# A change to a kernel

A Trainium2 kernel in raw Bass. Each change is traced through the code before it is run; then its result is given, and at the end why.

## The inputs

From the reference program:

~~~python
D_MODEL = 2048
BATCH = 1
SEQ = 256
DEPTH = 1
CHUNK = 64
Q_BLOCK = 128
ROPE_THETA = 10000.0
EPS = 1e-6
MIX_WIDTH = D_MODEL
HEAD_DIM = 128
A_WIDTH = MIX_WIDTH // 2
B_WIDTH = MIX_WIDTH - A_WIDTH
A_HEADS = A_WIDTH // HEAD_DIM
B_HEADS = B_WIDTH // HEAD_DIM
IDX_HEADS = 16
IDX_DIM = 64
TOPK_MAX = 256
SPLITS = (A_WIDTH, A_WIDTH, A_WIDTH, A_WIDTH, IDX_HEADS * IDX_DIM, IDX_DIM, IDX_HEADS,
          B_WIDTH, B_WIDTH, B_WIDTH, B_WIDTH)
N_IN = sum(SPLITS)
GRID_W = 64
N_Q_HEADS = 8
N_KV_HEADS = 2
Q_PER_KV = N_Q_HEADS // N_KV_HEADS
ATTN_W = N_Q_HEADS * HEAD_DIM
KV_W = N_KV_HEADS * HEAD_DIM
HYENA_W = D_MODEL - ATTN_W
HYENA_GROUPS = 8
HYENA_ORDER = 2
SHORT_TAPS = 3
FILTER_EMB = 33
FILTER_HIDDEN = 64
DECAY_TARGET = 1e-2
FAST_DECAY_PCT = 0.3
SLOW_DECAY_PCT = 1.5
IN_W = (HYENA_ORDER + 1) * HYENA_W + ATTN_W + 2 * KV_W + 2 * D_MODEL
D_FF = -(-8 * D_MODEL // (3 * 256)) * 256
_drawn_inputs = setup_inputs
def setup_inputs(seed=0):
    out = dict(first_inputs(seed))
    for name, value in second_inputs(seed + 1).items():
        if name != "x":
            out[name + "_2"] = value
    return out
def setup_inputs(seed=0):
    import zlib
    import numpy as np
    out = dict(_drawn_inputs(seed))
    spreads = {}
    factors = {'ada_b': 3.035,
     'norm_g': 7.099,
     'q_norm_g': 8.0,
     'k_norm_g': 8.0,
     'idx_k_norm_g': 8.0,
     'hgrn_lb_logits': 8.0,
     'hgrn_norm_g': 26.101,
     'b_gate_2': 64.0,
     'hy_conv_b_2': 51.432,
     'flt_b1_2': 64.0,
     'flt_b2_2': 64.0,
     'flt_b3_2': 64.0,
     'flt_freq_2': 64.0,
     'q_norm_g_2': 46.018,
     'k_norm_g_2': 37.933,
     'mix_norm_g_2': 3.631,
     'flt_w1_2': 8.0,
     'flt_w2_2': 8.0,
     'flt_w3_2': 8.0,
     'flt_w4_2': 8.0,
     'ffn_norm_g_2': 8.0}
    for name, (base, spread) in spreads.items():
        noise = np.random.default_rng([zlib.crc32(name.encode()), seed]).standard_normal(out[name].shape)
        drawn = base * np.exp(spread * noise) if base else spread * noise
        out[name] = jnp.asarray(drawn.astype(out[name].dtype))
    for name, factor in factors.items():
        out[name] = (out[name] * factor).astype(out[name].dtype)
    return out
~~~

## The kernel

This version passes the check below. Parts that the changes do not touch are left out, as marked.

~~~python
import math
from contextlib import ExitStack
import numpy as np
import concourse.bass as bass
from concourse import mybir
from concourse.alu_op_type import AluOpType as ALU
F32 = mybir.dt.float32
F32R = mybir.dt.float32r
I32 = mybir.dt.int32
ACT = mybir.ActivationFunctionType
AX = mybir.AxisListType
P = 128
SEQ = 256
TT = SEQ // P
D = 2048
KT = D // P
# ... lines 17 to 21 left out
IDX_H, IDX_D = 16, 64
# ... lines 23 to 29 left out
HY = 1024
# ... lines 31 to 58 left out
C_NORM, C_MIX, C_FFN, C_CW, C_CB, C_HB, C_AB = 0, KT, 2 * KT, 3 * KT, P, P + 24, P + 32
# ... lines 60 to 75 left out
LEAD = 3
STREAMS = ("v", "x1", "x0")
# ... lines 78 to 83 left out
STREAM_AT = ((10, 12, 18, 20), (26, 28, 34, 36), (42, 44, 50, 52))
# ... lines 85 to 111 left out
    def part(self, j, n=0):
# ... lines 113 to 118 left out
    def step(self, part, share=1e9):
# ... lines 120 to 132 left out
def build(nc, a, out):
    Gemm.chunks = Gemm.groups_before = 0
    ctx = ExitStack()
    with ctx:
# ... lines 137 to 151 left out
        cols = sb("cols", [P, 2 * P])
# ... lines 153 to 174 left out
        xtmp = sb("xtmp", [P, 4, SEQ])
# ... lines 176 to 235 left out
        lb, lb_tmp = proj[:, :, I_Q:I_Q + A_W], xtmp[:].rearrange("p a n -> p (a n)")
# ... lines 237 to 250 left out
        sn_filter = xtmp[:].rearrange("p a n -> p (a n)")[:, 0:5 * P].rearrange("p (a n) -> p a n", a=5)
# ... lines 252 to 255 left out
        proj2 = sb("proj2", [P, TT, N_IN2], F32, st)
# ... lines 257 to 268 left out
        decay = proj2[:, :, B_G:B_G + HY]
        kc_f, ks_f = (proj2[:, :, B_G + (2 + q) * HY:B_G + (3 + q) * HY] for q in range(2))
        z_tok = proj2[:, :, 0:HY]
        x0T = [proj2[:, c // 4, HY + (c % 4) * SEQ:HY + (c % 4) * SEQ + SEQ] for c in range(8)]
        q2T, k2T, v2 = (proj2[:, :, c:] for c in (B_Q, B_K, B_V))
        w4 = gate
        dft_t = gate[:, 0:2 * TT * SEQ].rearrange("p (a t n) -> p a t n", a=2, t=TT)
        merged = proj2[:, :, 0:D]
        y_t = [proj2[:, c // 4, D + (c % 4) * SEQ:D + (c % 4) * SEQ + SEQ] for c in range(8)]
# ... lines 278 to 292 left out
        v_chain, a_chain = sem("v_chain"), sem("a_chain")
# ... lines 294 to 309 left out
        def later(parts):
            return [p + LEAD for p in parts]
# ... lines 312 to 352 left out
        def multiply_group(pe, gm, j, stat, before=None, beside=None):
# ... lines 354 to 357 left out
            for n in range(gm.parts):
# ... lines 359 to 364 left out
                for i in range(HT):
                    k = HT * n + i
                    x_hi, x_lo = stat(k, j)
                    for t in range(TT):
                        tok = slice(t * P, t * P + P)
                        for q, (l, r) in enumerate(((x_hi, hi), (x_hi, lo), (x_lo, hi))):
# ... lines 371 to 375 left out
        def multiply(pe, gm, stat, before=None, beside=None):
# ... lines 377 to 379 left out
        used = {"v": sem("used_v"), "a": sem("used_a")}
        units, count = {}, {"v": 0, "a": 0}
        order = []
        seen = {"v": 0, "a": 0}
        def bank(pe, key, reader):
            u = len(order)
            if u >= len(pm):
                r, n = order[u - len(pm)]
                pe.wait_ge(used[r], n)
            count[reader] += 1
            order.append((reader, count[reader]))
            assert key not in units, key
            units[key] = (u, reader, count[reader])
            return pm[u % len(pm)]
        def content(eng, key, reader=None):
            u, r, n = units[key]
            if reader is not None:
                assert r == reader and seen[r] == n - 1, (key, r, n, seen)
                seen[r] = n
            eng.wait_ge(filled, u + 1)
            return pm[u % len(pm)]
        signals = {}
        def sig(name):
            if name not in signals:
                signals[name] = sem(name)
            return signals[name]
# ... lines 406 to 427 left out
        def _(pe):
            def mm(o, l, r, start=True, stop=True, **kw):
                return nc.tensor.matmul(o, l, r, start=start, stop=stop, **kw)
            def drained(key):
                _, r, n = units[key]
                pe.wait_ge(used[r], n)
            def turn_unit(name, src, u):
                b = bank(pe, (name, u), "v")
                for k in (2 * u, 2 * u + 1):
                    for t in range(TT):
                        i = nc.tensor.transpose(b[:, ((k % 2) * TT + t) * P:((k % 2) * TT + t + 1) * P],
                                                src[:, t, k * P:k * P + P], ident[:])
                i.then_inc(filled, 1)
            def turn_rows(name, src, k_tiles):
                for u in range(k_tiles // 2):
                    turn_unit(name, src, u)
            def turning(parts):
                todo = [(name, src, u) for name, src, k_tiles in parts for u in range(k_tiles // 2)]
# ... lines 446 to 481 left out
            def turn_heads_unit(name, src, u, reader):
                b = bank(pe, (name, u), reader)
                for h in (2 * u, 2 * u + 1):
                    for t in range(TT):
                        o = ((h % 2) * TT + t) * P
                        i = nc.tensor.transpose(b[:, o:o + P], src[:, t, h * HD:h * HD + HD], ident[:])
                i.then_inc(filled, 1)
            def recurrence():
# ... lines 490 to 497 left out
                for q, (n, t) in enumerate(((0, 0), (0, 1), (1, 0), (1, 1))):
# ... lines 499 to 511 left out
            def turn_scaled(n):
                for x, (name, src) in enumerate((("qa", qa), ("ka", ka), ("qb", proj[:, :, R_Q:R_Q + A_W]))):
                    for u in (2 * n, 2 * n + 1):
                        yield TURN_AT[n] + x
                        pe.wait_ge(sig("scaled"), 8 * (n + 1))
                        turn_heads_unit(name, src, u, "a")
# ... lines 518 to 573 left out
            def attend_beside():
                for x, (name, c0) in enumerate((("q", A_Q), ("k", A_K))):
# ... lines 576 to 609 left out
            def block_one():
# ... lines 611 to 613 left out
                for u, p in enumerate(MIX_PARTS):
# ... lines 615 to 617 left out
            def rows_turned(name, src, at, ready):
                for u, p in enumerate(at):
                    yield p
                    ready(u)
                    turn_unit(name, src, u)
# ... lines 623 to 629 left out
            def i2(p):
                return g_i2.part(0) + p
            def filter_spectrum():
                for n in range(2):
                    yield i2(LAYER_AT[n])
                    pe.wait_ge(sig(f"sin{n + 1}"), 1)
                    mm(bank(pe, ("layer", n), "v")[:, 0:P], w23[:, n], h3T[:]).then_inc(filled, 1)
                for i in range(4 * TT):
                    yield i2(TAPS_AT + i // 2)
# ... lines 639 to 644 left out
                yield i2(NORM_AT)
# ... lines 646 to 651 left out
                for i in range(8):
                    yield i2(SPEC_AT + i)
# ... lines 654 to 662 left out
            def hyena():
                for x, name in enumerate(STREAMS):
                    for u, p in enumerate(STREAM_AT[x]):
                        yield i2(p)
                        evacuated(pe, g_i2, 2 * x + u // 2)
                        turn_unit(name, proj2[:, :, PLACE_I2[2 * x]:], u)
                for t in range(TT):
                    yield i2(Z_AT + t)
                    pe.wait_ge(sig("z_ready"), 1)
                    for u in range(2):
                        b = bank(pe, ("z", t, u), "a")
                        for c in range(4):
                            m = nc.tensor.transpose(b[:, c * P:c * P + P], y_t[4 * u + c][:, t * P:t * P + P], ident[:])
                        m.then_inc(filled, 1)
                for i in range(8):
                    yield i2(ZSPEC_AT + i)
# ... lines 679 to 685 left out
                for c in range(8):
                    yield i2(CONV_AT + c)
# ... lines 688 to 692 left out
                    for j, src in ((0, kc_f), (1, ks_f)):
                        for m_ in range(TT):
                            m = mm(b[:, 0:SEQ], src[:, m_, c * P:c * P + P], dft_t[:, j, m_], start=(q == 0), stop=(q == 3))
                            q += 1
                    m.then_inc(filled, 1)
            def attend_second():
                for u in range(NH // 2 + 1):
                    yield i2(QK2_AT + u // 2 if u < NH // 2 else QK2_AT + 3)
# ... lines 701 to 710 left out
                for i in range(n + 6):
                    yield i2(AT2_AT + i)
# ... lines 713 to 732 left out
                for u in range(NH // 2):
                    yield i2(YA_AT + u)
# ... lines 735 to 765 left out
            pe.sem_inc(sig("act_used"), 2)
# ... lines 767 to 780 left out
        def _(dve):
            v = nc.vector
            links = [0]
            def link(ins):
                links[0] += 1
                ins.then_inc(v_chain, 1)
                dve.wait_ge(v_chain, links[0])
            def drained(key):
                _, r, n = units[key]
                dve.wait_ge(used[r], n)
            def turned_by(key):
                dve.wait_ge(filled, units[key][0] + 1)
# ... lines 793 to 826 left out
            def halves_of(name, k_tiles, k0, scale=None, shift=None):
                def lows_of(u):
                    for k in (2 * u, 2 * u + 1):
                        dve.wait_ge(sig("x_hi"), turned[0] + k + 1)
                        i = v.tensor_tensor(h_lo[:, k0 + k], xtmp[:, k % 4], h_hi[:, k0 + k].bitcast(F32), ALU.subtract)
                        i.then_inc(*((used["v"], 1) if k % 2 else (sig("lo_step"), 1)))
# ... lines 833 to 835 left out
                for u in range(n + 1):
                    if u < n:
                        b = content(dve, (name, u))
                        for k in (2 * u, 2 * u + 1):
# ... lines 840 to 842 left out
                            src = b[:, (k % 2) * SEQ:(k % 2) * SEQ + SEQ]
                            if scale is None:
                                i = v.tensor_copy(xtmp[:, k % 4], src)
                            elif shift is None:
                                i = v.tensor_scalar(xtmp[:, k % 4], src, scale(k), None, ALU.mult)
                            else:
                                i = v.tensor_scalar(xtmp[:, k % 4], src, scale(k), shift(k), ALU.mult, ALU.add)
                            i.then_inc(sig("x_tmp"), 1)
                    if u >= 1:
                        content(dve, (name, u - 1), "v")
# ... lines 853 to 857 left out
            def tile_lows(name, at, k0=0, scale=None):
                base = tiles[0]
                tiles[0] += len(at)
                for u, p in enumerate(at):
                    yield p
                    b = content(dve, (name, u), "v")
                    dve.wait_ge(sig("tile_hi"), base + u + 1)
                    k = k0 + 2 * u
                    if scale is None:
                        i = v.tensor_tensor(h_lo[:, k:k + 2], b[:, :].rearrange("p (k n) -> p k n", k=2),
                                            h_hi[:, k:k + 2].bitcast(F32), ALU.subtract)
                    else:
                        for q in range(2):
                            i = v.scalar_tensor_tensor(h_lo[:, k + q], b[:, q * SEQ:q * SEQ + SEQ], scale(2 * u + q),
                                                       h_hi[:, k + q].bitcast(F32), ALU.mult, ALU.subtract)
                    i.then_inc(used["v"], 1)
# ... lines 874 to 902 left out
            def normalise(name):
# ... lines 904 to 910 left out
                dve.sem_inc(sig(name + "_rows"), 1)
            def head_scale(name, src, n, d):
                m = hs[:, 0:2, 0:n]
                dve.wait_ge(sig(name + "_sq"), 1)
                link(v.tensor_reduce(m, src.rearrange("p t (h d) -> p t h d", d=d), AX.X, ALU.add))
# ... lines 916 to 919 left out
            flat_tmp = xtmp[:].rearrange("p a n -> p (a n)")
# ... lines 921 to 961 left out
            dve.sem_inc(gate_used, 2)
            dve.wait_ge(sig("rows_clear"), 3)
            v.tensor_copy(cols[:, 0:P], content(dve, "ra", "v")[:, 0:P]).then_inc(used["v"], 1)
            v.tensor_copy(cols[:, P:2 * P], content(dve, "rb", "v")[:, 0:P]).then_inc(used["v"], 1)
            v.tensor_copy(w1T[:, 0, 0:EMB], content(dve, "w1", "v")[:, 0:EMB]).then_inc(used["v"], 1)
# ... lines 967 to 972 left out
            dve.sem_inc(sig("w1_split"), 1)
# ... lines 974 to 1032 left out
            link(v.tensor_tensor(mod_cols[:], mod_bank[:, 0:2 * KT], cols[:, C_AB:C_AB + 2 * KT], ALU.add))
            link(v.scalar_tensor_tensor(g_col[:], mod_cols[:, KT:2 * KT], 1.0, cols[:, C_NORM:C_NORM + KT], ALU.add, ALU.mult))
# ... lines 1035 to 1053 left out
            def recurrence():
# ... lines 1055 to 1061 left out
                yield D_AT[0] + LEAD
# ... lines 1063 to 1066 left out
                for m, (n, t) in enumerate(((0, 0), (0, 1), (1, 0), (1, 1))):
                    yield D_AT[m] + 2 * LEAD
# ... lines 1069 to 1072 left out
                    for q, (o, x) in enumerate(((qa[:, t, c], qc), (ka[:, t, c], kc[:, t, c]), (qc, qc), (kc[:, t, c], kc[:, t, c]))):
# ... lines 1074 to 1077 left out
                for h in range(NH + 1):
                    if h < NH:
                        yield HEAD_AT + 2 * h + LEAD
                        b = content(dve, ("ds", h, 0), "v")
                        b1 = content(dve, ("ds", h, 1))
# ... lines 1083 to 1088 left out
                        i.then_inc(used["v"], 1)
                        drained(("ds", h, 0))
                        content(dve, ("ds", h, 1), "v")
                        dve.sem_inc(used["v"], 1)
                        dve.sem_inc(sig("state_ready"), 1)
                        b = content(dve, ("aT", h), "v")
# ... lines 1095 to 1098 left out
                        i.then_inc(used["v"], 1)
                        drained(("aT", h))
                        dve.sem_inc(sig("a_ready"), 1)
                    if h >= 1:
                        yield HEAD_AT + 2 * h + 1 + LEAD
                        b = content(dve, ("oT", h - 1), "v")
                        v.tensor_copy(heads(proj, R_Q)[:, :, h - 1], b[:, 0:TT * HD].rearrange("p (t d) -> p t d", d=HD))\
                         .then_inc(used["v"], 1)
                drained(("oT", NH - 1))
                dve.sem_inc(sig("or_ready"), 1)
                for t in range(TT):
                    yield OUT_AT + LEAD - 1 + t
# ... lines 1111 to 1113 left out
                yield OUT_AT + LEAD + 3
# ... lines 1115 to 1117 left out
                for t in range(TT):
                    for h in range(NH):
# ... lines 1120 to 1123 left out
                        if h % 4 == 3:
                            yield OUT_AT + LEAD + 4 + 2 * t + h // 4
                dve.wait_ge(v_chain, links[0])
            def index():
                n = 0
                for t in range(TT):
                    nk = P * (t + 1)
                    if t == 0:
                        yield INDEX_AT[1] + LEAD
                        dve.wait_ge(sig("adm_in"), 16)
                    for j in range(IDX_H // 2):
                        yield INDEX_AT[1 + t] + j + LEAD
# ... lines 1136 to 1148 left out
                    for r in range(TOPK // 8):
                        if r % 2 == 0:
                            yield INDEX_AT[1 + t] + IDX_H // 2 + LEAD + r // 2
                        link(v.max(top8[:, t], w))
                        link(v.match_replace(w, top8[:, t], w, REPLACED))
                    yield INDEX_AT[1 + t] + IDX_H // 2 + LEAD + TOPK // 16
# ... lines 1155 to 1157 left out
                for j in range(ADA_GATE):
                    yield INDEX_AT[2] + IDX_H // 2 + 2 + j // 2 + LEAD
                    v.tensor_copy(gate[:, j * GW:j * GW + GW], content(dve, ("gate", j), "v")[:, :]).then_inc(used["v"], 1)
                    yield 0.7
            def attend_beside():
                n = len(AT_STEPS)
                for i in range(n + 6):
                    yield AT_AT + i + LEAD
                    if i < n:
                        t, h = AT_STEPS[i]
                        nk = at_keys(i)
                        b = content(dve, ("at1", "s", i), "v")
# ... lines 1170 to 1172 left out
                        v.scalar_tensor_tensor(s, b[:, 0:nk], hs[:, t, h:h + 1], sel_add[:, t, 0:nk], ALU.mult, ALU.add)\
                         .then_inc(used["v"], 1)
                        drained(("at1", "s", i))
                        v.tensor_reduce(nm[:, i:i + 1], s, AX.X, ALU.max, negate=True).then_inc(sig("at1_scores"), 1)
                    if i >= 6:
                        x = i - 6
                        t, h = AT_STEPS[x]
                        b = content(dve, ("at1", "o", x), "v")
# ... lines 1181 to 1183 left out
                        v.scalar_tensor_tensor(heads(proj, A_Q)[:, t, h], b[:, 0:HD], rs[:, x:x + 1],
                                               heads(proj, A_G)[:, t, h], ALU.mult, ALU.mult).then_inc(used["v"], 1)
                        if x in (n // 2 - 1, n - 1):
                            drained(("at1", "o", x))
                            dve.sem_inc(sig("mix_a"), 1)
# ... lines 1189 to 1192 left out
            def turn_tables():
                for w in range(2):
                    g = gains[:, w].unsqueeze(1).to_broadcast([P, TT, HD]).rearrange("p t (a h) -> p t a h", a=2)
                    for q, x in enumerate((cos_q, sin_q)):
# ... lines 1197 to 1202 left out
            def rotate_gained(x, w, t):
                n = x.shape[-2]
                t1, t2 = (flat_tmp[:, q * GW:q * GW + n * HD].rearrange("p (n a h) -> p n a h", n=n, a=2) for q in range(2))
                for q, o in enumerate((t1, t2)):
# ... lines 1207 to 1215 left out
            def queries_and_keys():
# ... lines 1217 to 1226 left out
                yield HEAD_AT + 2 * NH + 1 + LEAD + 1
                for r in range(2):
                    link(v.tensor_copy(rp1[:, :, r * IDX_D:r * IDX_D + IDX_D], ki[:, :, 0]))
                dve.sem_inc(sig("ki_roped"), 1)
# ... lines 1231 to 1237 left out
                dve.sem_inc(sig("qi_roped"), 1)
                yield from turn_tables()
                for x, (c0, j0) in enumerate(((A_Q, IN_Q), (A_K, IN_K))):
# ... lines 1241 to 1250 left out
                    if x == 0:
                        link(v.tensor_scalar(m, m, HD ** -0.5, None, ALU.mult))
                        dve.sem_inc(sig("qk_roped"), 1)
                    else:
                        dve.sem_inc(sig("k_turned"), 1)
            def block_one():
# ... lines 1257 to 1259 left out
                yield g_in.part(IN_RG + 1, LEAD)
# ... lines 1261 to 1272 left out
            def residual(gm, name, gated):
                def step(j):
# ... lines 1275 to 1277 left out
                    if gated:
# ... lines 1279 to 1281 left out
                        dve.sem_inc(sig(name + "_added"), 1)
# ... lines 1283 to 1285 left out
            def hidden_layer(n):
                if n:
                    v.tensor_scalar(h3T[:], content(dve, ("layer", n - 1), "v")[:, 0:P], f_cols[:, n:n + 1], None, ALU.add)\
                     .then_inc(used["v"], 1)
                    drained(("layer", n - 1))
                else:
                    link(v.tensor_scalar(h3T[:], h3T[:], f_cols[:, n:n + 1], None, ALU.add))
                link(v.tensor_scalar(h3T[:], h3T[:], f_cols[:, 3:4], None, ALU.mult))
                yield 0.8
                def last(i):
                    i.then_inc(sig(f"sin{n + 1}"), 1)
                    dve.wait_ge(sig(f"sin{n + 1}"), 1)
                yield from sine(sn_filter, h3T[:], h3T[:], P, 0, last)
            def i2(p):
                return g_i2.part(0) + p
            def filter_taps():
                yield i2(SINE_AT[0])
                dve.wait_ge(sig("f_cols_in"), 16 * 8)
                dve.wait_ge(sig("z_used"), EMB // FK)
                yield from hidden_layer(0)
                for n in range(1, 3):
                    yield i2(SINE_AT[n])
                    yield from hidden_layer(n)
                dve.wait_ge(sig("decay_in"), 16)
                for i in range(4 * TT):
                    yield i2(TAPS_AT + i // 2 + LEAD)
                    t, n = i // 4, i % 4
                    b = content(dve, ("taps", t, n), "v")
                    o = (n % 2) * GW
                    v.tensor_tensor((hf if n < 2 else hb)[:, t, o:o + GW], b[:, :], decay[:, t, o:o + GW], ALU.mult)\
                     .then_inc(used["v"], 1)
                drained(("taps", 1, 3))
                yield i2(ABS_AT)
                link(v.memset(hb[0:1, 0], 0.0))
                w4v = w4[:].rearrange("p (t n) -> p t n", t=TT)
                for t in range(TT):
                    v.scalar_tensor_tensor(w4v[:, t], hf[:, t], -1.0, hf[:, t], ALU.mult, ALU.max).then_inc(v_chain, 1)
                    links[0] += 1
                    yield i2(ABS_AT + 3 * t + 1)
                    link(v.scalar_tensor_tensor(decay[:, t], hb[:, t], -1.0, hb[:, t], ALU.mult, ALU.max))
                    yield i2(ABS_AT + 3 * t + 2)
                    link(v.tensor_tensor(decay[:, t], decay[:, t], w4v[:, t], ALU.add))
                    yield i2(ABS_AT + 3 * t + 3)
                dve.sem_inc(sig("abs_ready"), 1)
                for t in range(TT):
                    link(v.tensor_tensor(w4v[:, t], hf[:, t], hb[:, t], ALU.subtract))
                    yield i2(ABS_AT + 2 * t + 7)
                    link(v.tensor_tensor(hf[:, t], hf[:, t], hb[:, t], ALU.add))
                    yield i2(ABS_AT + 2 * t + 8)
                    link(v.tensor_copy(hb[:, t], w4v[:, t]))
                dve.sem_inc(sig("taps_ready"), 1)
                yield i2(NORM_AT + LEAD)
                b = content(dve, "norm", "v")
                link(v.tensor_scalar(hn[:], b[:, 0:8], float(SEQ), None, ALU.mult))
                v.reciprocal(hn[:], hn[:]).then_inc(used["v"], 1)
                drained("norm")
            def hyena():
                for x, name in enumerate(STREAMS):
                    part = 2 - x
                    for u, p in enumerate(STREAM_AT[x]):
                        yield i2(p + LEAD)
                        b = content(dve, (name, u), "v")
                        for q in range(2):
# ... lines 1349 to 1359 stand in the diff
                                i.then_inc(used["v"], 1)
                                drained((name, u))
                            else:
                                link(i)
                            if part == 1:
                                link(v.tensor_tensor(y_t[c], y_t[c], o, ALU.mult))
                    if part == 1:
                        dve.sem_inc(sig("z_ready"), 1)
                for i in range(4):
                    yield i2(ZSPEC_AT + 2 * i + 1 + LEAD)
                    n, m_ = i // 2, i % 2
                    o = slice(n * GW, n * GW + GW)
                    bc = content(dve, ("zspec", n, m_, 0), "v")
                    if i == 0:
                        dve.wait_ge(used["a"], units[("spec", 1, 1, 1)][2])
                    re, im = kc_f[:, m_, o], ks_f[:, m_, o]
                    bs = content(dve, ("zspec", n, m_, 1), "v")
                    link(v.tensor_tensor(flat_tmp[:, 0:GW], bc[:, :], im, ALU.mult))
                    link(v.tensor_tensor(flat_tmp[:, GW:2 * GW], bs[:, :], re, ALU.mult))
                    v.tensor_tensor(re, bc[:, :], re, ALU.mult).then_inc(used["v"], 1)
                    v.tensor_tensor(im, bs[:, :], im, ALU.mult).then_inc(used["v"], 1)
                    drained(("zspec", n, m_, 1))
                    link(v.tensor_tensor(re, re, im, ALU.subtract))
                    link(v.tensor_tensor(im, flat_tmp[:, 0:GW], flat_tmp[:, GW:2 * GW], ALU.add))
                    dve.sem_inc(sig("y_spec"), 1)
                for c in range(8):
                    yield i2(CONV_AT + c + LEAD)
                    b = content(dve, ("conv", c), "v")
                    link(v.tensor_scalar(y_t[c], y_t[c], cols[:, C_HB + c:C_HB + c + 1], None, ALU.mult))
                    v.scalar_tensor_tensor(y_t[c], b[:, 0:SEQ], hn[:, c:c + 1], y_t[c], ALU.mult, ALU.add)\
                     .then_inc(used["v"], 1)
                    drained(("conv", c))
                    link(v.tensor_tensor(y_t[c], y_t[c], x0T[c], ALU.mult))
                dve.sem_inc(sig("y_ready"), 1)
                for u in range(4):
                    yield i2(Y_AT + u)
                    dve.wait_ge(sig("y_hi"), u + 1)
                    y = proj2[:, u // 2, D + (u % 2) * 2 * SEQ:D + (u % 2) * 2 * SEQ + 2 * SEQ].rearrange("p (k n) -> p k n", k=2)
                    v.tensor_tensor(h_lo[:, 2 * u:2 * u + 2], y, h_hi[:, 2 * u:2 * u + 2].bitcast(F32), ALU.subtract)\
                     .then_inc(sig("y_lo"), 1)
            def rotate_second(x, w, t):
                n = x.shape[-2]
                t1, t2 = (flat_tmp[:, q * GW:q * GW + n * HD].rearrange("p (n d) -> p n d", n=n) for q in range(2))
                def quarters(y):
                    return y.rearrange("p (b a h) -> p b a h", b=2, a=2)
                for q in range(2):
                    v.tensor_tensor(quarters(turns2[:, q]), quarters(gains2[:, w]), ax[:, q, t].rearrange("p (b h) -> p b h", b=2)
                                    .unsqueeze(2).to_broadcast([P, 2, 2, HD // 4]), ALU.mult).then_inc(v_chain, 1)
                    links[0] += 1
                dve.wait_ge(v_chain, links[0])
                for q, o in enumerate((t1, t2)):
                    v.tensor_tensor(o, x, turns2[:, q].unsqueeze(1).to_broadcast([P, n, HD]), ALU.mult).then_inc(v_chain, 1)
                    links[0] += 1
                dve.wait_ge(v_chain, links[0])
                a1, a2, ax_ = (y.rearrange("p n (b a h) -> p (n b) a h", b=2, a=2) for y in (t1, t2, x))
                v.tensor_tensor(ax_[:, :, 0], a1[:, :, 0], a2[:, :, 1], ALU.subtract).then_inc(v_chain, 1)
                links[0] += 1
                link(v.tensor_tensor(ax_[:, :, 1], a1[:, :, 1], a2[:, :, 0], ALU.add))
            def rotations():
                yield i2(ROTATE_AT)
                dve.wait_ge(sig("ax_in"), 48)
                dve.wait_ge(sig("qk2_sq"), 1)
                q = hs[:, :, 0:NH]
                v.tensor_scalar(q, q, 1.0 / HD, EPS, ALU.mult, ALU.add).then_inc(sig("qk2_ms"), 1)
                for t in range(TT):
                    for h in range(0, NH, 4):
                        rotate_second(heads(proj2, B_Q)[:, t, h:h + 4], 0, t)
# ... lines 1427 to 1430 left out
                dve.sem_inc(sig("qk2_roped"), 1)
                yield i2(ROTATE_AT + 11)
# ... lines 1433 to 1435 left out
                for t in range(TT):
                    rotate_second(heads(proj2, B_K, 2)[:, t], 1, t)
# ... lines 1438 to 1440 left out
                for t in range(TT):
                    for h in range(2):
                        x = heads(proj2, B_K, 2)[:, t, h]
# ... lines 1444 to 1446 left out
                dve.sem_inc(sig("qk2_roped"), 1)
            def attend_second():
                n = TT * NH
                for i in range(n + 6):
                    yield i2(AT2_AT + i + LEAD)
                    if i < n:
                        t, h = i // NH, i % NH
                        b = content(dve, ("at2", "s", i), "v")
# ... lines 1455 to 1457 left out
                        v.tensor_scalar(x, b[:, 0:SEQ], hs[:, t, h:h + 1], None, ALU.mult).then_inc(used["v"], 1)
                        drained(("at2", "s", i))
                        v.tensor_reduce(nm[:, i:i + 1], x, AX.X, ALU.max, negate=True).then_inc(sig("at2_scores"), 1)
                    if i >= 6:
                        x = i - 6
                        t, h = x // NH, x % NH
                        b = content(dve, ("at2", "o", x), "v")
                        dve.wait_ge(sig("at2_weights"), x + 1)
                        link(v.reciprocal(rs[:, x:x + 1], rs[:, x:x + 1]))
                        v.tensor_scalar(heads(proj2, B_Q)[:, t, h], b[:, 0:HD], rs[:, x:x + 1], None, ALU.mult)\
                         .then_inc(used["v"], 1)
                drained(("at2", "o", n - 1))
                dve.sem_inc(sig("o2_rows"), 1)
                yield from tile_lows("ya", [i2(YA_AT + u + LEAD) for u in range(NH // 2)], 8)
# ... lines 1472 to 1475 left out
            def second_rows():
                yield from tile_lows("h2", later(H2_PARTS), 0, lambda k: cols[:, C_MIX + k:C_MIX + k + 1])
# ... lines 1478 to 1484 left out
            def gates(j):
# ... lines 1486 to 1490 left out
                for t in range(TT):
                    i = v.scalar_tensor_tensor(proj2[:, t, PLACE_I2[j]:PLACE_I2[j] + GW], pair[:, t], rr[:, 0, t:t + 1],
# ... lines 1493 to 1501 left out
            def branches(j):
# ... lines 1503 to 1506 left out
                mg, gt = merged[:, :, o], proj2[:, :, B_G + D * (j % 2):B_G + D * (j % 2) + D][:, :, o]
                if j % 2:
# ... lines 1509 to 1511 left out
                    dve.sem_inc(sig("merged_rows"), 1)
# ... lines 1513 to 1516 left out
            def last_rows():
                yield from tile_lows("mg", later(MG_PARTS))
                yield from tile_lows("h3", later(H3_PARTS), 0, lambda k: cols[:, C_FFN + k:C_FFN + k + 1])
# ... lines 1520 to 1532 left out
            def activate(g):
# ... lines 1534 to 1545 left out
                dve.sem_inc(sig("act_ready"), 1)
# ... lines 1547 to 1565 left out
        def _(act):
            s = nc.scalar
            links = [0]
            def link(ins):
                links[0] += 1
                ins.then_inc(a_chain, 1)
                act.wait_ge(a_chain, links[0])
            def turned_by(key):
                act.wait_ge(filled, units[key][0] + 1)
            def squares(name, j):
                for t in range(TT):
                    if j or t:
                        act.wait_ge(sig(name + "_sq"), TT * j + t)
                    s.activation(xtmp[:, 0:2].rearrange("p a n -> p (a n)"), x_res[:, t, j * GW:j * GW + GW], ACT.Square,
# ... lines 1580 to 1583 left out
            def tile_highs(name, at, k0=0, scale=None):
                for u, p in enumerate(at):
                    yield p
                    b = content(act, (name, u))
                    k = k0 + 2 * u
                    if scale is None:
                        i = s.activation(h_hi[:, k:k + 2], b[:, :].rearrange("p (k n) -> p k n", k=2), ACT.Copy)
                    else:
                        for q in range(2):
                            i = s.activation(h_hi[:, k + q], b[:, q * SEQ:q * SEQ + SEQ], ACT.Copy, scale=scale(2 * u + q))
                    i.then_inc(sig("tile_hi"), 1)
            turned = [0]
            def highs(k_tiles, k0):
                for k in range(k_tiles):
                    act.wait_ge(sig("x_tmp"), turned[0] + 1)
                    s.activation(h_hi[:, k0 + k], xtmp[:, (k0 + k) % 4], ACT.Copy).then_inc(sig("x_hi"), 1)
                    turned[0] += 1
            def first_group(gm, units=KT // HT):
# ... lines 1602 to 1604 left out
                for n in range(-ahead, gm.parts):
                    if n + ahead < units:
# ... lines 1607 to 1642 left out
            act.sem_inc(sig("mod_read"), 2)
# ... lines 1644 to 1648 left out
            for q, name in enumerate(("flt_b1_2", "flt_b2_2", "flt_b3_2", "flt_freq_2")):
# ... lines 1650 to 1655 left out
            for q, name in enumerate(("flt_w2_2", "flt_w3_2")):
# ... lines 1657 to 1673 left out
            for q, name in enumerate(("q_norm_g", "k_norm_g", "idx_k_norm_g", "hgrn_norm_g")):
                w = IDX_D if q == 2 else HD
                act.dma_start(gains[:, q, 0:w], a[name][0].partition_broadcast(P)).then_inc(sig("gains_in"), 16)
            def roots(name, columns):
                act.wait_ge(sig(name + "_ms"), 1)
                for i, m in enumerate(columns):
                    s.activation(m, m, ACT.Sqrt).then_inc(sig(name + "_root"), 1)
            def read_in(j):
# ... lines 1682 to 1688 left out
                if j == IN_RQ - 1:
                    for q in range(2):
                        evacuated(act, g_in, IN_F + q)
                    act.sem_inc(sig("rf_sig"), 1)
            def recurrence():
# ... lines 1694 to 1697 left out
                yield D_AT[0] - 1 + LEAD
                b = content(act, "dec", "a")
                s.activation(dec[:].rearrange("p h c -> p (h c)"), b[:, 0:4 * NH], ACT.Exp).then_inc(used["a"], 1)
                for m, (n, t) in enumerate(((0, 0), (0, 1), (1, 0), (1, 1))):
                    if m == 3:
                        yield from heads_turned(0)
                    yield D_AT[m] + LEAD
                    if m:
                        act.wait_ge(sig("scaled"), 4 * m)
                    b = content(act, ("D", t, n, 0), "a")
                    s.activation(decays[0], b[:, :], ACT.Exp).then_inc(sig("decays"), 1)
                    s.activation(decays[1], b[:, :], ACT.Exp, scale=-1.0).then_inc(used["a"], 1)
                    for j in (1, 2):
                        yield D_AT[m] + j + LEAD
                        b = content(act, ("D", t, n, j), "a")
                        s.activation(decays[j + 1], b[:, :], ACT.Exp).then_inc(used["a"], 1)
                    act.wait_ge(used["a"], units[("D", t, n, 2)][2])
                    act.sem_inc(sig("decays"), 3)
# ... lines 1716 to 1722 left out
                yield OUT_AT + LEAD + 2
                act.wait_ge(sig("or_ms"), 1)
                s.activation(ho[:], ho[:], ACT.Sqrt).then_inc(sig("or_root"), 1)
            def head_unit(name, dst, u):
                b = content(act, (name, u), "a")
                s.activation(dst[:, 2 * u:2 * u + 2].rearrange("p h n -> p (h n)"), b[:, :], ACT.Copy).then_inc(used["a"], 1)
            def heads_turned(n):
                for x, (name, dst) in enumerate((("qa", qaT), ("ka", kaT), ("qb", qbT))):
                    for u in (2 * n, 2 * n + 1):
                        yield TURN_AT[n] + x + LEAD
                        head_unit(name, dst, u)
            def index():
                for u in range(IDX_H // 4):
                    yield INDEX_AT[0] + u // 2 + LEAD
                    head_unit("qi", qiT, u)
                yield INDEX_AT[0] + 2 + LEAD
                b = content(act, ("ki", 0), "a")
                s.activation(kiT[:], b[:, 0:SEQ], ACT.Copy).then_inc(used["a"], 1)
                n = 0
                for t in range(TT):
                    nk = P * (t + 1)
                    for j in range(IDX_H // 2):
                        yield INDEX_AT[1 + t] + j + LEAD
                        b = content(act, ("ix", t, j), "a")
                        if n >= 2:
                            act.wait_ge(sig("relu_used"), n - 1)
                        s.activation(sc_r[:, 2 * (n % 2):2 * (n % 2) + 2, 0:nk],
                                     b[:, :].rearrange("p (r n) -> p r n", r=2)[:, :, 0:nk], ACT.Relu,
                                     scale=IDX_D ** -0.5).then_inc(used["a"], 1)
                        act.wait_ge(used["a"], units[("ix", t, j)][2])
                        act.sem_inc(sig("relu_done"), 1)
                        n += 1
            def attend_beside():
                for x, (name, dst) in enumerate((("q", qT1), ("k", kT1))):
                    for u in range(NH // 2):
                        yield QK_AT + 3 * x + u // 2 + LEAD
                        head_unit(name, dst, u)
                n = len(AT_STEPS)
                for i in range(n + 2):
                    yield AT_AT + i + LEAD + 1
                    if i < n:
# ... lines 1764 to 1766 left out
                        s.activation(sc_p1[:, i % 4, 0:at_keys(i)], sc_s1[:, i % 4, 0:at_keys(i)], ACT.Exp,
                                     bias=nm[:, i:i + 1], accum_out=rs[:, i:i + 1]).then_inc(sig("at1_weights"), 1)
                    if i >= 2:
                        x = i - 2
                        b = content(act, ("at1", "w", x), "a")
                        if x >= 4:
                            turned_by(("at1", "o", x - 4))
                        s.activation(sc_pT1[:, x % 4].rearrange("p c n -> p (c n)")[:, 0:at_keys(x)], b[:, 0:at_keys(x)],
                                     ACT.Copy).then_inc(used["a"], 1)
            def norms():
                yield g_in.part(IN_S + 2, 1)
                roots("ki", (hn[:, 0:TT],))
                for x, (c0, j0) in enumerate(((A_Q, IN_Q), (A_K, IN_K))):
# ... lines 1780 to 1788 left out
                    act.sem_inc(sig("qk_sq"), 1)
                    yield g_in.part(j0 + 2, 7)
                    act.wait_ge(sig("qk_ms"), x + 1)
                    m = hs[:, :, NH * x:NH * x + NH]
                    s.activation(m, m, ACT.Sqrt).then_inc(sig("qk_root"), 1)
                yield K_SCALED_AT
                act.wait_ge(sig("k_turned"), 1)
                for h in range(NH):
                    for t in range(TT):
                        k = heads(proj, A_K)[:, t, h]
                        i = s.activation(k, k, ACT.Copy, scale=hs[:, t, NH + h:NH + h + 1])
                        i.then_inc(a_chain, 1)
                        links[0] += 1
                    if h % 2:
                        yield K_SCALED_AT + (h + 1) // 2
                act.wait_ge(a_chain, links[0])
                act.sem_inc(sig("qk_roped"), 1)
            def block_one():
                yield from recurrence()
                yield from index()
                yield from attend_beside()
                yield from tile_highs("mix", later(MIX_PARTS))
                yield from tile_highs("h2", later(H2_PARTS), 0, lambda k: cols[:, C_MIX + k:C_MIX + k + 1])
                yield g_i2.part(0, 6)
                root("h2", rr[:, 0])
            def gate_loads():
                ada_v = a["ada_w"][0].rearrange("(p k) n -> p k n", k=KT)
                for i in range(ADA_GATE * RING):
                    yield GATE_AT[0] - LEAD if i < 2 else GATE_AT[i - 2] + 4
                    g, c = i // RING, i % RING
                    act.wait_ge(gate_used, i + 1)
                    act.dma_start(gate_raw[i % 2], ada_v[:, CK * c:CK * c + CK, 2 * D + g * GW:2 * D + g * GW + GW])\
                       .then_inc(gate_landed[i % 2], 16)
            chain, norm_work, gate_work = Spare(block_one()), Spare(norms()), Spare(gate_loads())
            beside = ((chain, 1e9), (norm_work, 1.2), (gate_work, 1e9))
            groups(g_in, range(1, g_in.groups), read_in, None, beside)
            assert norm_work.over and gate_work.over
            squares_h2 = squares_of("h2", lambda j: act.wait_ge(sig("h2_added"), j + 1))
            groups(g_o, range(g_o.groups), lambda j: read_in(g_in.groups - 1) if j < 0 else None, squares_h2, ((chain, 1e9),))
            act.dma_start(ax[:], a["axial"]).then_inc(sig("ax_in"), 16)
            act.dma_start(gains2[:, 0], a["q_norm_g_2"][0].partition_broadcast(P)).then_inc(sig("ax_in"), 16)
            act.dma_start(gains2[:, 1], a["k_norm_g_2"][0].partition_broadcast(P)).then_inc(sig("ax_in"), 16)
            def sigmoid_of(j):
                evacuated(act, g_i2, j)
                g = proj2[:, :, PLACE_I2[j]:PLACE_I2[j] + GW]
                s.activation(g, g, ACT.Sigmoid).then_inc(sig("bg_sig"), 1)
            def out_i2(j):
                pair = multiplied(act, g_i2, j)
                if j == 0:
                    act.wait_ge(sig("h2_scale"), 1)
                for t in range(TT):
                    i = s.activation(proj2[:, t, PLACE_I2[j]:PLACE_I2[j] + GW], pair[:, t], ACT.Copy, scale=rr[:, 0, t:t + 1])
                    if t == 0:
                        i.then_inc(a_chain, 1)
                        links[0] += 1
                i.then_inc(evac[pair_of(g_i2, j)], 1)
            def i2(p):
                return g_i2.part(0) + p
            def read_i2(j):
                if j == I2_X0:
                    turned_by(("v", 3))
                if j < I2_G:
                    out_i2(j)
            def beside_i2(j):
                if j > I2_G:
                    sigmoid_of(j - 1)
            def filter_spectrum():
                yield i2(HRING + 8)
                act.dma_start(decay, a["decay"].rearrange("(t p) n -> p t n", p=P)).then_inc(sig("decay_in"), 16)
                act.dma_start(dft[:], a["dft"]).then_inc(sig("dft_in"), 16)
                for t in range(TT):
                    act.dma_start(w4[t * HID:t * HID + HID, :], a["flt_w4_2"][0]).then_inc(sig("w4_in"), 16)
                for i in range(8):
                    yield i2(SPEC_AT + i + LEAD)
                    n, m_, j = i // 4, i // 2 % 2, i % 2
                    b = content(act, ("spec", n, m_, j), "a")
                    o = slice(n * GW, n * GW + GW)
                    s.activation((kc_f, ks_f)[j][:, m_, o], b[:, :], ACT.Copy).then_inc(used["a"], 1)
                    if i == 0:
# ... lines 1868 to 1873 stand in the diff
                        b = content(act, ("z", t, u), "a")
                        turned_by(("x0", 3))
                        s.activation(z_tok[:, t, u * GW:u * GW + GW], b[:, :], ACT.Copy).then_inc(used["a"], 1)
                for u in range(4):
                    yield i2(Y_AT + u)
                    act.wait_ge(sig("y_ready"), 1)
                    y = proj2[:, u // 2, D + (u % 2) * 2 * SEQ:D + (u % 2) * 2 * SEQ + 2 * SEQ].rearrange("p (k n) -> p k n", k=2)
                    s.activation(h_hi[:, 2 * u:2 * u + 2], y, ACT.Copy).then_inc(sig("y_hi"), 1)
            def squares_second():
                for x, (c0, n, j0, j1) in enumerate(((B_Q, NH, I2_Q, I2_Q + 1), (B_K, 2, I2_KV, I2_KV))):
                    for h in range(n):
                        if h % 4 == 0:
                            yield g_i2.part(j0 + h // 4 + 1, HRING - 1)
                            evacuated(act, g_i2, j0 + h // 4)
                        for t in range(TT):
                            i = s.activation(sq_junk2[:], heads(proj2, c0, n)[:, t, h], ACT.Square,
                                             accum_out=hs[:, t, NH * x + h:NH * x + h + 1])
                            link(i)
                        yield 0.9
                    act.sem_inc(sig("qk2_sq"), 1)
                    yield i2(ROTATE_AT + 2 if x == 0 else ROTATE_AT + 12)
                    act.wait_ge(sig("qk2_ms"), x + 1)
                    m = hs[:, :, NH * x:NH * x + n]
                    s.activation(m, m, ACT.Sqrt).then_inc(sig("qk2_root"), 1)
            def attend_second():
                for u in range(NH // 2 + 1):
                    yield i2((QK2_AT + u // 2 if u < NH // 2 else QK2_AT + 3) + LEAD)
                    b = content(act, ("q2", u) if u < NH // 2 else ("k2", 0), "a")
                    dst = q2T[:, :, 2 * HD * u:2 * HD * u + 2 * HD] if u < NH // 2 else k2T[:, :, 0:2 * HD]
                    for t in range(TT):
                        i = s.activation(dst[:, t].rearrange("p (h n) -> p h n", h=2),
                                         b[:, :].rearrange("p (h t n) -> p t h n", h=2, t=TT)[:, t], ACT.Copy)
                        if t == 0:
                            i.then_inc(a_chain, 1)
                            links[0] += 1
                    i.then_inc(used["a"], 1)
                n = TT * NH
                for i in range(n + 2):
                    yield i2(AT2_AT + i + LEAD + 1)
                    if i < n:
                        act.wait_ge(sig("at2_scores"), i + 1)
                        if i >= 4:
                            turned_by(("at2", "w", i - 4))
                        s.activation(sc_p[:, i % 4], sc_s[:, i % 4], ACT.Exp,
                                     bias=nm[:, i:i + 1], accum_out=rs[:, i:i + 1]).then_inc(sig("at2_weights"), 1)
                    if i >= 2:
                        x = i - 2
                        b = content(act, ("at2", "w", x), "a")
                        if x >= 4:
                            turned_by(("at2", "o", x - 4))
                        s.activation(sc_pT[:, x % 4].rearrange("p c n -> p (c n)"), b[:, 0:SEQ], ACT.Copy).then_inc(used["a"], 1)
                yield from tile_highs("ya", [i2(YA_AT + u + LEAD) for u in range(NH // 2)], 8)
            groups(g_i2, (0,), None, lambda j: squares_h2(g_o.groups), ((chain, 1e9),))
            assert chain.over
            attention = Spare(attend_second())
            groups(g_i2, range(1, g_i2.groups), read_i2, beside_i2,
                   ((Spare(filter_spectrum()), 1e9), (Spare(hyena()), 1e9), (attention, 1e9), (Spare(squares_second()), 1.2)))
            def block_two():
                yield from tile_highs("mg", later(MG_PARTS))
                yield from tile_highs("h3", later(H3_PARTS), 0, lambda k: cols[:, C_FFN + k:C_FFN + k + 1])
# ... lines 1934 to 1945 left out
            for g in range(n_ff):
                groups(g_f, (2 * g,), None, None if g else lambda j: squares_h3(g_o2.groups), () if g else ((chain, 1e9),))
                for n in range(g_f.parts):
                    high(act, g_f, 2 * g + 1, n)
                    if n == HRING - 1:
# ... lines 1951 to 1955 left out
                        for t in range(TT):
                            i = s.activation(act_t[:, act_slot(g), t], pair[:, t], ACT.Silu, scale=rr[:, 1, t:t + 1])
# ... lines 1958 to 1967 left out
        def _(sp):
# ... lines 1969 to 1975 left out
            def beside_in(j):
                if j == g_in.groups - 1:
                    sp.wait_ge(filled, units[("at1", "s", len(AT_STEPS) - 1)][0] + 1)
# ... lines 1979 to 2000 left out
        def _(pool):
# ... lines 2002 to 2006 left out
            def filter_sum(e):
# ... lines 2008 to 2027 left out
                pool.sem_inc(sig("z_used"), 1)
# ... lines 2029 to 2118 left out
~~~

## The check

Each version is built for the chip and then run in the instruction-level simulator with its race detector on. The run must end, and the outputs must be finite and agree with the reference within bounds. A version can fail by a data race, a semaphore race, a deadlock, NaN or inf, wrong values, a read of memory that it has not written, or a refusal by the build. The simulator fills memory that was never written with NaN and refuses most reads of bytes that still belong to an earlier tile.

## Change 1, to the kernel above

~~~diff
--- before.py
+++ after.py
@@ -1349,11 +1349,12 @@
                             c = 2 * u + q
                             f = part * 8 + c
                             src = b[:, q * SEQ:q * SEQ + SEQ]
-                            o = {2: y_t[c], 1: xtmp[:, 3], 0: x0T[c]}[part]
+                            o = {2: y_t[c], 1: xtmp[:, 2 + q], 0: x0T[c]}[part]
                             def tap(j):
                                 w = C_CW + 24 * j + f
                                 return cols[:, w:w + 1]
-                            link(v.tensor_scalar(o, src, tap(1), cols[:, C_CB + f:C_CB + f + 1], ALU.mult, ALU.add))
+                            if q == 0:
+                                dve.wait_ge(sig("middle_taps"), 4 * x + u + 1)
                             link(v.scalar_tensor_tensor(o[:, 1:SEQ], src[:, 0:SEQ - 1], tap(0), o[:, 1:SEQ], ALU.mult, ALU.add))
                             i = v.scalar_tensor_tensor(o[:, 0:SEQ - 1], src[:, 1:SEQ], tap(2), o[:, 0:SEQ - 1], ALU.mult, ALU.add)
                             if q:
@@ -1868,6 +1869,20 @@
                         act.wait_ge(sig("taps_ready"), 1)
                         act.dma_start(dft_t, a["dft_t"]).then_inc(sig("dft_t_in"), 16)
             def hyena():
+                for x, name in enumerate(STREAMS):
+                    part = 2 - x
+                    for u, p in enumerate(STREAM_AT[x]):
+                        yield i2(p + LEAD)
+                        b = content(act, (name, u))
+                        if part == 1 and u:
+                            act.wait_ge(used["v"], units[(name, u - 1)][2])
+                        for q in range(2):
+                            c = 2 * u + q
+                            f = part * 8 + c
+                            o = {2: y_t[c], 1: xtmp[:, 2 + q], 0: x0T[c]}[part]
+                            i = s.activation(o, b[:, q * SEQ:q * SEQ + SEQ], ACT.Identity, bias=cols[:, C_CB + f:C_CB + f + 1],
+                                             scale=cols[:, C_CW + 24 + f:C_CW + 25 + f])
+                        i.then_inc(sig("middle_taps"), 1)
                 for t in range(TT):
                     yield i2(Z_AT + t + LEAD)
                     for u in range(2):
~~~

### Trace

1. Hunk by hunk.
 - DVE `hyena`, `o`: the x1 stream (part 1) moves from `xtmp[:, 3]` for both q to `xtmp[:, 2 + q]`.
 - DVE `hyena`, middle tap: the linked `tensor_scalar` is removed. At q == 0 a wait on a new semaphore, `middle_taps >= 4 * x + u + 1`, takes its place.
 - ACT `hyena`: for twelve (stream, u) steps, two `ACT.Identity` activations read bank (name, u), with bias and scale from `cols`, and write `y_t[c]`, `xtmp[:, 2 + q]` or `x0T[c]`. The second one increments `middle_taps`. For part 1 and u > 0, ACT first waits on `used["v"]` at the count of (name, u - 1).

2. Operands of the activation. The removed line computed src * tap(1) + bias, with tap(1) at column `C_CW + 24 + f`. The new scale is `cols[:, C_CW + 24 + f:C_CW + 25 + f]`, the same column, and the bias is `C_CB + f`, also unchanged. The Trainium skill's ScalarE page gives func(scale * in + bias) with per-partition [128,1] operands, and a PSUM source is allowed. The output is 256 fp32 columns in SBUF. Legal, and the same value apart from rounding.

3. Semaphore counts. x=0, u=0 waits for 1; x=1, u=1 waits for 6; x=2, u=3 waits for 12. ACT increments once per step in the same nesting, so 1 to 12 match. The increment sits on the second activation. ACT is a strict FIFO, and the first activation's output is not read before the second completes. The printed `tile_highs` scale branch has the same shape: two activations with one increment. The counts are sound.

4. Does the bank reading order hold? `content(act, (name, u))` has no reader, so `seen` is untouched, and it waits `filled >= u+1` for the unit. DVE keeps `content(dve, (name, u), "v")` and now also waits for ACT's two reads before its own first read. The bank is released by DVE's `used["v"]`, which follows both. ACT and DVE never read this bank at once, and PE cannot refill it early.

5. Can the waits form a cycle? Both engines reach the work at `i2(p + LEAD)`. For x1, u=1, ACT waits for the DVE step of u=0, which sits at part 26 + 3, while ACT is at 28 + 3. That DVE step needs only ACT's `middle_taps` 5, issued at ACT's part 29. The ring code around these steps is left out, but no printed wait points back. No cycle is visible.

6. Targets `y_t` and `x0T`. `y_t` is proj2 columns 2048 to 3071 and `x0T` is 1024 to 2047. For x0, ACT has waited on `filled` for (x0, 0). PE issues that after all four x1 turns, so rows turned earlier have been read. DVE reads `y_t[c]` only after `middle_taps` for v, and in the x1 step after its own link chain. ACT does not write `y_t` again in x1. These two targets close.

7. Target `xtmp[:, 2]`. It covers flat columns 512 to 767. `sn_filter` takes flat columns 0 to 5 * 128 - 1 = 639, so 512 to 639 are shared with the DVE sine work. The old slot 3 (768 to 1023) was clear of it. Do sine steps fall beside parts 29 to 39? `SINE_AT` and `TAPS_AT` are left out, so this stays open and the verdict does not rest on it.

8. Target `xtmp[:, 3]`, x1 stream, u=0 on DVE (c = 0, 1). The order for q=0 is: tap(0) linked, tap(2) into `xtmp[:, 2]` with `link(i)`, then `link(v.tensor_tensor(y_t[0], y_t[0], o, ALU.mult))`. For q=1: tap(0) linked on `xtmp[:, 3]`, then tap(2) with `i.then_inc(used["v"], 1)`, then `drained((name, u))`. Only after that comes `link(v.tensor_tensor(y_t[c], y_t[c], o, ALU.mult))`, which reads `xtmp[:, 3]`.

9. What does ACT wait for at u=1? `act.wait_ge(used["v"], units[(name, u - 1)][2])` is met exactly by the tap(2) instruction of q=1, u=0. DVE's multiply reading `xtmp[:, 3]` is issued after that increment, and its own completion goes only to `v_chain`, on which ACT does not wait here. ACT q=0 writes `xtmp[:, 2]`, whose multiply was linked before the increment: ordered. ACT q=1 then writes `xtmp[:, 3]` with nothing from DVE's multiply before it. This is a write against an outstanding read.

10. Could another edge order them? `content(act, ("x1", 1))` waits on PE's turn at part 28. That turn needs `evacuated(pe, g_i2, 2)` and a bank release from an earlier unit, and neither follows DVE's multiply, issued at DVE part 29. The other route is the weight ring: ACT's high for a part near 31 would have to depend on a DVE low issued after the multiply. That needs a ring distance of one part. The ring lines and `HRING` are left out; the i2 offsets `HRING + 8` and `HRING - 1` suggest a deeper ring than that, though they do not prove it. DVE's multiply for u=2 (DVE part 37) and ACT's write for u=3 (ACT part 39) repeat the same distance of two parts.

11. Does ACT's q=0 activation give the multiply time? It probably lets the multiply finish in simulated time, since each is a 256-column operation. A clock gap is not an order, however, and the race detector looks for a semaphore path. So values may well come out right while the access pair stays unordered.

12. First trip u=0: ACT has no `used["v"]` wait before writing `xtmp[:, 2:4]`. Earlier DVE users of `flat_tmp` in block one are far back. `rotate_second` depends on `qk2_sq`, from the query groups after x0, so it comes later, and DVE runs it after its own x1 steps. Only the sine question of step 7 remains, and it would also be a race.

13. Weighing. Operands, counts, banks and `y_t`/`x0T` close. The fault met first is in the x1 stream at u=1. The release ACT uses, `used["v"]`, fires at tap(2), before the multiply that reads `xtmp[:, 3]`, and ACT overwrites that slot. The possible overlap of `xtmp[:, 2]` with `sn_filter` ranks behind it. The forecast is a data race on `xtmp[:, 3]` between ACT's Identity write and DVE's multiply; only an unseen ring dependency of short distance would save it.

Verdict before the run: it fails with a data race (chance of passing: 10 in 100).

### Result

The version failed with a data race.

~~~text
RaceCondition: Single-core race (core 0)
WRITE(xtmp) without proper synchronization with prior op READ(xtmp) which is DVE instruction #809, but this WRITE is only synchronized with DVE instructions through #808.
Prior Instruction I-11995 : DVE TensorTensor wait:S[used_v]>=101 out=[dt.float32@proj2_set+2304:[[17408, 128], [1, 256]]] in=[dt.float32@proj2_set+2304:[[17408, 128], [1, 256]], dt.float32@xtmp_set+768:[[1024, 128], [1, 256]]] op=AluOpType.mult  update:S[v_chain]++1
Current Instruction I-14904 : ACT Activation out=[dt.float32@xtmp_set+768:[[1024, 128], [1, 256]]] in=[dt.float32@pm3_set+256:[[512, 128], [1, 256]], dt.float32@cols_set+139:[[256, 128], [1, 1]], dt.float32@cols_set+83:[[256, 128], [1, 1]], 0] func=ActivationFunctionType.Identity  update:S[middle_taps]++1
~~~

## Trying a fix

Step 9 found this fault. DVE #809 is the u=0, q=1 multiply reading `xtmp+768`; I-14904, with scale column 83 and hence f=11, is ACT's u=1, q=1 write. `used_v` 101 orders only through #808. The release must follow the multiply.

~~~diff
--- before.py
+++ after.py
@@ -1358,4 +1358,7 @@
                             link(v.scalar_tensor_tensor(o[:, 1:SEQ], src[:, 0:SEQ - 1], tap(0), o[:, 1:SEQ], ALU.mult, ALU.add))
                             i = v.scalar_tensor_tensor(o[:, 0:SEQ - 1], src[:, 1:SEQ], tap(2), o[:, 0:SEQ - 1], ALU.mult, ALU.add)
+                            if part == 1:
+                                link(i)
+                                i = v.tensor_tensor(y_t[c], y_t[c], o, ALU.mult)
                             if q:
                                 i.then_inc(used["v"], 1)
@@ -1363,6 +1366,4 @@
                             else:
                                 link(i)
-                            if part == 1:
-                                link(v.tensor_tensor(y_t[c], y_t[c], o, ALU.mult))
                     if part == 1:
                         dve.sem_inc(sig("z_ready"), 1)
~~~

For x1, tap(2) is linked and the q=1 multiply carries the single `used["v"]` increment, so ACT's existing wait covers both slot readers. `drained` still precedes `z_ready`, and all counts and semaphores stay. PE gets the bank one instruction later, which adds no cycle. The main risk is step 7: `sn_filter` shares flat columns 512 to 639 with `xtmp[:, 2]`, and the left-out sine schedule may overlap it. Chance of passing: 77 in 100.

The patched version failed with a data race.

~~~text
RaceCondition: Single-core race (core 0)
WRITE(xtmp) without proper synchronization with prior op WRITE(xtmp) which is Activation instruction #525, but this WRITE is only synchronized with Activation instructions through #524.
Prior Instruction I-14903 : ACT Activation wait:S[used_v]>=101 out=[dt.float32@xtmp_set+512:[[1024, 128], [1, 256]]] in=[dt.float32@pm3_set:[[512, 128], [1, 256]], dt.float32@cols_set+138:[[256, 128], [1, 1]], dt.float32@cols_set+82:[[256, 128], [1, 1]], 0] func=ActivationFunctionType.Identity 
[cut]
~~~

### A second try, on top of the first

The first fault is gone: I-11995's pair is ordered, and a fault that it hid now shows. The prior write, I-14903, is ACT's x1 u=1, q=0 Identity on `xtmp+512` (column 82, f=10). It and #524 belong to ACT; the current write is cut off. That is likely DVE's sine work: `sn_filter` covers flat columns 0 to 639, so 512 to 639 lie in `xtmp[:, 2]`, and after the u=0 step DVE has seen only `middle_taps` 5. The line `xtmp[:, 2 + q]` set it off, as step 7 left open. The slot must stay clear of `sn_filter`, and only 384 columns do. Both q therefore take `xtmp[:, 3]`, with a signal each way per tile: `middle_taps` when written, `x1_used` once multiplied. `x0` counts then start at 13.

~~~diff
--- before.py
+++ after.py
@@ -1350,10 +1350,12 @@
                             f = part * 8 + c
                             src = b[:, q * SEQ:q * SEQ + SEQ]
-                            o = {2: y_t[c], 1: xtmp[:, 2 + q], 0: x0T[c]}[part]
+                            o = {2: y_t[c], 1: xtmp[:, 3], 0: x0T[c]}[part]
                             def tap(j):
                                 w = C_CW + 24 * j + f
                                 return cols[:, w:w + 1]
-                            if q == 0:
-                                dve.wait_ge(sig("middle_taps"), 4 * x + u + 1)
+                            if part == 1:
+                                dve.wait_ge(sig("middle_taps"), c + 5)
+                            elif q == 0:
+                                dve.wait_ge(sig("middle_taps"), (1 if part == 2 else 13) + u)
                             link(v.scalar_tensor_tensor(o[:, 1:SEQ], src[:, 0:SEQ - 1], tap(0), o[:, 1:SEQ], ALU.mult, ALU.add))
                             i = v.scalar_tensor_tensor(o[:, 0:SEQ - 1], src[:, 1:SEQ], tap(2), o[:, 0:SEQ - 1], ALU.mult, ALU.add)
@@ -1366,4 +1368,6 @@
                             else:
                                 link(i)
+                            if part == 1:
+                                dve.sem_inc(sig("x1_used"), 1)
                     if part == 1:
                         dve.sem_inc(sig("z_ready"), 1)
@@ -1876,13 +1880,14 @@
                         yield i2(p + LEAD)
                         b = content(act, (name, u))
-                        if part == 1 and u:
-                            act.wait_ge(used["v"], units[(name, u - 1)][2])
                         for q in range(2):
                             c = 2 * u + q
                             f = part * 8 + c
-                            o = {2: y_t[c], 1: xtmp[:, 2 + q], 0: x0T[c]}[part]
+                            if part == 1 and c:
+                                act.wait_ge(sig("x1_used"), c)
+                            o = {2: y_t[c], 1: xtmp[:, 3], 0: x0T[c]}[part]
                             i = s.activation(o, b[:, q * SEQ:q * SEQ + SEQ], ACT.Identity, bias=cols[:, C_CB + f:C_CB + f + 1],
                                              scale=cols[:, C_CW + 24 + f:C_CW + 25 + f])
-                        i.then_inc(sig("middle_taps"), 1)
+                            if q or part == 1:
+                                i.then_inc(sig("middle_taps"), 1)
                 for t in range(TT):
                     yield i2(Z_AT + t + LEAD)
~~~

Flat columns 768 to 1023 miss `sn_filter`, and each ACT write to them follows the previous multiply. The counts run 1 to 4, 5 to 12 and 13 to 16, and the two engines still take turns at the bank. New risks are a cycle within one part, since ACT's q=1 now needs DVE's q=0 of that step, one more semaphore, and a later fault still hidden. Both engines likely reach the step without needing more of each other. Chance of passing: 80 in 100.

The patched version passed the check.

The pass confirms that ordering the slot's reuse and leaving `xtmp[:, 2]` clear both faults; it does not confirm that the second writer was the sine work, a guess at left-out lines, and nothing was run on a chip. ACT keeps the middle taps of all twelve (stream, u) steps. In x1 its q=1 tap now waits for DVE's q=0 multiply of the same step; in change 1 it could follow the q=0 tap directly, and DVE's q=0 work waited for both taps. The first try's later `used["v"]` increment stays, now more order than PE's bank release needs. No hunk of the second try was tested alone.

## Why change 1 failed

The rule comes from the first message: a write must be synchronized with the prior read, and a wait covers only what precedes its increment. Before the change DVE wrote, read and multiplied the x1 scratch itself, and waited for each step on `v_chain` or, after the q=1 tap(2), on `used["v"]`, so no other engine's reuse needed a signal.

The second message gives the same rule for two writes: where two pieces of work write the same scratch columns, the later write must be synchronized with the prior one, or their columns must be apart. Before the change the x1 scratch was `xtmp[:, 3]`, wholly outside `sn_filter`, and the same engine used both.

On a chip the engines are ordered only by semaphores, so the hazard exists. ACT's q == 0 activation comes first and may usually outlast the multiply; whether data would be spoiled is unclear, not run.

The trace in hindsight. Step 9 decided the first verdict, and the message names exactly that pair at u=1. The part numbers 29, 31, 37 and 39, the `middle_taps` values and the column ranges recount correctly. Step 10 left the ring distance open because its lines are left out; the result settles that no such path orders the pair. Step 11's view that values may come out right is a guess, not run. Step 7's question about `xtmp[:, 2]` deserved its place: once the first fault was gone, the run showed a race on offset 512. That the other writer is the sine work fits the column ranges but is not shown. The patched version takes the scratch off those columns, so it does not have that overlap.

To carry over. When part of one engine's chain moves to another engine and both share a scratch buffer, check that a chain of waits orders each reuse after the other engine's last access to the scratch has completed. A PSUM bank release may fire before that access. If the scratch also grows or moves, check its new columns against every other view of the same buffer, and either order the uses that overlap or keep the columns apart.
